# A change to a kernel

A Trainium2 kernel in raw Bass. Each change is traced through the code before it is run; then its result is given, and at the end why.

## The inputs

From the reference program:

~~~python
D_MODEL = 1024
BATCH = 1
SEQ = 256
DEPTH = 1
DEC_BATCH = 8
DEC_SEQ = 8
PAST_LEN = 2048
PAGE_SIZE = 128
D_SSM = D_MODEL // 2
SSM_GROUP = 16
N_GROUPS = D_SSM // SSM_GROUP
SSM_STATE = 64
ML_HEADS = 4
ML_DK = 128
ML_DV = 128
D_ML = ML_HEADS * ML_DV
ML_CHUNK = 64
N_EXPERTS = 32
TOP_K = 4
D_EXPERT = D_MODEL
SWIGLU_LIMIT = 7.0
SWIGLU_ALPHA = 1.702
MOE_BLOCK = 128
D_PLE = 256
RMS_EPS = 1e-6
D_IN = D_SSM + 4 * D_ML + 2 * ML_HEADS + 2 * D_MODEL
kernel_name = 'hybrid_s5_mlstm_moe_step'
~~~

The reference program's inputs, by name, type and shape:

~~~text
x_prompt: float32 [1, 256, 1024]
x_sample: float32 [8, 8, 1024]
p_prompt: float32 [1, 1, 256, 256]
p_sample: float32 [1, 8, 8, 256]
state_ssm_re: float32 [1, 8, 32, 64]
state_ssm_im: float32 [1, 8, 32, 64]
state_ml_c: float32 [1, 8, 4, 128, 128]
state_ml_n: float32 [1, 8, 4, 128]
state_ml_m: float32 [1, 8, 4]
g_mix: float32 [1, 1024]
w_in: float32 [1, 1024, 4616]
ssm_a_re: float32 [1, 32, 64]
ssm_a_im: float32 [1, 32, 64]
ssm_log_dt: float32 [1, 32]
ssm_b_re: float32 [1, 32, 64, 16]
ssm_b_im: float32 [1, 32, 64, 16]
ssm_c_re: float32 [1, 32, 16, 64]
ssm_c_im: float32 [1, 32, 16, 64]
ssm_d: float32 [1, 32, 16]
ssm_w_glu: float32 [1, 512, 512]
ssm_b_glu: float32 [1, 512]
ml_b_ig: float32 [1, 4]
ml_b_fg: float32 [1, 4]
w_ssm_up: float32 [1, 512, 1024]
w_ml_up: float32 [1, 512, 1024]
w_out: float32 [1, 1024, 1024]
g_ffn: float32 [1, 1024]
w_router: float32 [1, 1024, 32]
b_router: float32 [1, 32]
w_gate: float32 [1, 32, 1024, 1024]
b_gate: float32 [1, 32, 1024]
w_up: float32 [1, 32, 1024, 1024]
b_up: float32 [1, 32, 1024]
w_down: float32 [1, 32, 1024, 1024]
b_down: float32 [1, 32, 1024]
g_ple: float32 [1, 1024]
w_ple_gate: float32 [1, 1024, 1024]
w_ple_proj: float32 [1, 256, 1024]
g_final: float32 [1024]
~~~

## The kernel

This version passes the check below. Parts that the changes do not touch are left out, as marked.

~~~python
from contextlib import ExitStack
import concourse.bass as bass
from concourse import mybir
F32 = mybir.dt.float32
I32 = mybir.dt.int32
ALU = mybir.AluOpType
ACT = mybir.ActivationFunctionType
AX = mybir.AxisListType
P = 128
D = 1024
KD = D // P
NP_TOK, NB, LB = 256, 8, 8
NT = NP_TOK + NB * LB
TT = 3
TW = [128, 128, 64]
G, ST, GW = 32, 64, 16
NJ, NI = 4, 4
NK = NJ * NI
H = 4
NE = 32
SLOTS = 64
EXTRA = 20
NR = NE // 2
RING, SW = 12, 2048
ZT = 36
ZG = 6
ZU, ZQ, ZK, ZV, ZO, ZGS, ZGM = 0, 4, 8, 12, 16, 20, 28
EPS = 1e-6
KSCALE = float(P) ** -0.5
TWO_PI = 6.2831845
ROUND = 12582912.0
LIMIT, ALPHA = 7.0, 1.702
CONST = {}
_at = 0
for _name, _n in (("ident", P), ("ones", P), ("triu", P), ("slot", SLOTS), ("tloc", NT), ("amask", 448),
# ... lines 36 to 39 left out
CONST_W = _at
def hybrid_step(nc, t, o):
    ctx = ExitStack()
    with ctx:
        def sb(name, shape, dt=F32):
            return ctx.enter_context(nc.sbuf_tensor(name, shape, dt))
        def sem(name):
            return ctx.enter_context(nc.semaphore(name))
        bank = [ctx.enter_context(nc.psum_tensor(f"bank{i}", [P, 512], F32)) for i in range(8)]
# ... lines 49 to 53 left out
        BT = sb("BT", [P, 2, NJ, P])
        CT = sb("CT", [P, 2, NJ, P])
        rows = sb("rows", [P, 704])
# ... lines 57 to 60 left out
        def slot(s, n=SW):
            return ring[:, s * SW:s * SW + n]
        def c(name, n=None):
            a, b = CONST[name]
            return cst[:, a:b]
        def Z(n, m=1):
            return zT[:, n * NT:(n + m) * NT]
        def zz(a, n):
            return zT[:, a:a + n]
        ident = c("ident")
        ones = c("ones")
        x3 = xkv[:, :].rearrange("p (t d) -> p t d", t=TT)
        hn3 = hnT[:, :].rearrange("p (k n) -> p k n", k=KD)
        s5 = 6 * SW
        JW = NI * NT
        def S(n, w=JW):
            return ring[:, s5 + n:s5 + n + w]
# ... lines 78 to 87 left out
        def sm(w):
            at[0] += w
            return small[:, at[0] - w:at[0]]
        vec = sm(64)
        gpair = sm(16)
        V_LDT, V_ARE, V_AIM, V_GMIX, V_D, V_BGLU = 0, 16, 32, 48, 56, 60
        def v(off, n):
            return vec[:, off:off + n]
# ... lines 96 to 117 left out
        def M(a, n):
            return ring[:, ml + a:ml + a + n]
# ... lines 120 to 148 left out
        pproj = [CT[:, :].rearrange("p a j q -> p (a j q)"), zz(6400 + 1536, D), BT[:, :].rearrange("p a j q -> p (a j q)")]
        gfin = ring[:, 8 * SW:8 * SW + D]
        p_tok = zz(5632, TT * 256).rearrange("p (t d) -> p t d", t=TT)
        wpj = hrow[:, 0:2 * D].rearrange("p (k n) -> p k n", k=2)
        pT = hrow[:, 2 * D:2 * D + 2 * NT].rearrange("p (k n) -> p k n", k=2)
# ... lines 154 to 159 left out
        bt_full, wr_full, res_full, ple_full, gfin_full = (sem(n) for n in (
            "bt_full", "wr_full", "res_full", "ple_full", "gfin_full"))
        stored, stored_pool = sem("stored"), sem("stored_pool")
        sq_half, table_in = sem("sq_half"), sem("table_in")
        zeroed = sem("zeroed")
# ... lines 165 to 180 left out
        y_done, yd_ready, gelu_ready, glu_done, sgl_ready, ys_ready = (sem(n) for n in (
            "y_done", "yd_ready", "gelu_ready", "glu_done", "sgl_ready", "ys_ready"))
# ... lines 183 to 208 left out
            "hTt_done", "hT_ready", "pw_done", "pw_ready", "dn_done", "y_ready", "sc_done", "acc_add"))
        pj_done, pj_ready, pTt_done, pT_ready = (sem(n) for n in (
            "pj_done", "pj_ready", "pTt_done", "pT_ready"))
        shifted = sem("shifted")
        folded, unfolded = sem("folded"), sem("unfolded")
        rs_ready = sem("rs_ready")
        gt_done, gt_sig, fin_h, out_ready = sem("gt_done"), sem("gt_sig"), sem("fin_h"), sem("out_ready")
        block = ctx.enter_context(nc.Block())
        w_in = t["w_in"][0].rearrange("(k p) n -> p k n", p=P)
        def zcol(ch_):
            return 256 * ch_ if ch_ < 10 else 2568 + 256 * (ch_ - 10)
        def z_slot(ch_):
            i = ch_ if ch_ < 15 else ch_ + 3
            return i % ZG, i // ZG
        def wait_read(engine, s, n):
            if s % 4 == 2:
                engine.wait_ge((g_done, u_done, dn_done)[s // 4], n)
            else:
                engine.wait_ge(pair_free[s // 4], n)
        def w4(s):
            return ring[:, s * SW:(s + 2) * SW].rearrange("p (i n) -> p i n", i=4)
        def w3(s, k, n):
            return ring[:, s * SW:s * SW + k * n].rearrange("p (k n) -> p k n", k=k)
        wexp = [t[n][0].rearrange("e (t p i) n -> e t p i n", p=P, i=4) for n in ("w_gate", "w_up", "w_down")]
        def paired(x, j):
            return x[:, 512 * (j // 4) + j % 4:512 * (j // 4) + 512:4]
        USED0 = [5, 4, 4, 4, 3, 3, 0, 0, 1, 1, 1, 1]
        ZSTAGE = [range(6, 12), range(12, 18), range(18, 23), range(23, 28)]
        ZHEAD = [(29, 30), (31, 32), (33, 34), (35,)]
        GLU_BANK = [1, 5, 6, 0]
        PJ_BANK = [3, 6, 7]
        MID = NR // 2
        BU_BANK = [3, 4, 5, 6]
        def z_bank(n):
            return n % 3 if n < ZGM else 0
        WOUT = [10, 11, 8, 9]
        def rows256(name, i):
            return t[name][0, 256 * i:256 * i + 256].rearrange("(k p) n -> p k n", p=P)
        @block.sync
        def _(sp):
            xp = t["x_prompt"][0].rearrange("(t p) d -> p t d", p=P)
            xd = t["x_sample"].rearrange("b l d -> (b l) d")
            for tt in range(2):
                sp.dma_start(x3[:, tt, :], xp[:, tt, :]).then_inc(x_full[tt], 16)
            sp.dma_start(x3[0:64, 2, :], xd).then_inc(x_full[2], 16)
            sp.dma_start(cst[:, 0:P], t["cst"][:, 0:P]).then_inc(ident_full, 16)
            fl = "(a b) -> a b"
# ... lines 256 to 261 left out
            def load(s, src, k=2, n=D):
                sp.dma_start(w3(s, k, n), src).then_inc(slot_full[s], 16)
            def load_z(ch_):
                s, use = z_slot(ch_)
                if use:
                    sp.wait_ge(z_done, 2 * (ch_ - (ZG if ch_ < 15 else 3)) + 2)
                load(s, w_in[:, :, zcol(ch_):zcol(ch_) + 256], KD, 256)
# ... lines 269 to 293 left out
            def load_first(s):
                sp.dma_start(w4(s), wexp[s // 4][0, s % 4 // 2]).then_inc(slot_full[s], 16)
# ... lines 296 to 300 left out
            sp.dma_start(acc[0:64, 2, :], xd).then_inc(res_full, 16)
            sp.dma_start(p_tok[:, 0:2, :], t["p_prompt"][0, 0].rearrange("(t p) d -> p t d", p=P)).then_inc(ple_full, 16)
            sp.dma_start(p_tok[0:64, 2, :], t["p_sample"][0].rearrange("b l d -> (b l) d")).then_inc(ple_full, 16)
            sp.wait_ge(stored, 16 * H)
            for i in range(2, 4):
                load(WOUT[i], rows256("w_out", i))
            sp.wait_ge(zeroed, 7)
            sp.dma_start(yb[0:NE, :], t["b_down"][0]).then_inc(bt_full, 16)
            sp.wait_ge(z_done, ZT)
            sp.wait_ge(up_done, KD)
            for s in (4, 6):
                load_first(s)
            sp.dma_start(btab[0:NE, :], t["b_gate"][0]).then_inc(bt_full, 16)
            sp.dma_start(btab[NE:2 * NE, :], t["b_up"][0]).then_inc(bt_full, 16)
            sp.wait_ge(up_done, 2 * KD)
            sp.wait_ge(stored_pool, 16 * 9)
            sp.dma_start(wpj, rows256("w_ple_proj", 0)).then_inc(ple_full, 16)
            for s in (0, 2):
                load_first(s)
            sp.dma_start(wr_sb.rearrange("p (t i e) -> p t i e", t=2, i=4), t["w_router"][0].rearrange("(t p i) e -> p t i e", p=P, i=4)).then_inc(wr_full, 16)
            sp.wait_ge(out_done, 5)
            for s in (8, 10):
                load_first(s)
            def load_pass(e, n):
                for s in range(0, RING, 2):
                    wait_read(sp, s, n)
                    sp.dma_start(w4(s), wexp[s // 4][bass.ds(e, 1), s % 4 // 2].rearrange("a p i n -> (a p) i n")).then_inc(slot_full[s], 16)
# ... lines 328 to 351 left out
        def _(pool):
            ms_ = nc.gpsimd.memset
            ms_(xkv[64:128, 2 * D:3 * D], 0.0).then_inc(zeroed, 1)
            pool.wait_ge(zeroed, 1)
            ms_(rows[:, :], 0.0).then_inc(zeroed, 1)
            pool.wait_ge(zeroed, 2)
            ms_(hrow[0:H, 4 * 384:6 * 384], 0.0).then_inc(zeroed, 1)
            pool.wait_ge(zeroed, 3)
            pool.wait_ge(slot_full[1], 16)
            for n, name in enumerate(("ssm_b_re", "ssm_b_im")):
# ... lines 362 to 381 left out
            def spread_rows(h):
                row, dst, full = t["row_copy"][h:h + 1, :], rb2[h % 2], rb_full[h % 2]
                for d0, r0, n in ((0, 0, 256), (256, P, 192), (448, NT, 384)):
                    pool.dma_start(dst[:, d0:d0 + n], row[:, r0:r0 + n].to_broadcast([P, n])).then_inc(full, 16)
# ... lines 386 to 433 left out
        def _(act):
            a = nc.scalar.activation
            cnt = [0]
            def link(ins):
                cnt[0] += 1
                ins.then_inc(ach, 1)
                act.wait_ge(ach, cnt[0])
            def square(tt, src, scratch):
                a(scratch, src, ACT.Square, accum_out=rstd[:, tt:tt + 1]).then_inc(ssq_ready, 1)
            def sqrt(r, tt):
                act.wait_ge(sd_ready, 6 * r + 2 * tt + 1)
                a(rstd[:, tt:tt + 1], rstd[:, tt:tt + 1], ACT.Sqrt).then_inc(sd_ready, 1)
            def norm(r, tt, src, scratch):
                square(tt, src, scratch)
                sqrt(r, tt)
# ... lines 449 to 463 left out
            def z_evac(n):
                act.wait_ge(z_done, n + 1)
                a(Z(n), bank[z_bank(n)][:, 0:NT], ACT.Copy).then_inc(z_ready, 1)
            def bu_evac(j, part):
                if j:
                    act.wait_ge(rotin_done, j)
                for i in range(NI):
                    q = NI * part + i
                    act.wait_ge(bu_done, 8 * j + q + 1)
                    a((bu_r, bu_i)[part][:, i * NT:(i + 1) * NT], bank[BU_BANK[i]][:, 0:NT], ACT.Copy).then_inc(bu_ready, 1)
            def turns(j):
                F = tab[j % 2][1]
                for i in range(NI):
                    a(F[:, i * NT:i * NT + NT], c("tloc"), ACT.Copy, scale=fr[:, NI * j + i:NI * j + i + 1]).then_inc(fb_ready, 1)
            def sines(j):
                cos_, sin_ = tab[j % 2]
                act.wait_ge(fb_red, j + 1)
                a(cos_, sin_, ACT.Abs).then_inc(tab_ready, 1)
                a(sin_, sin_, ACT.Sin, scale=TWO_PI).then_inc(tab_ready, 1)
                act.wait_ge(tab_ready, 3 * j + 1)
                a(cos_, cos_, ACT.Sin, scale=-TWO_PI, bias=c("halfpi")).then_inc(tab_ready, 1)
            def gelu(j):
                act.wait_ge(yd_ready, j + 1)
                a(Z(ZU + j), Z(ZU + j), ACT.Gelu_apprx_tanh).then_inc(gelu_ready, 1)
# ... lines 488 to 502 left out
            for j in range(NJ):
# ... lines 504 to 509 left out
                for i in range(NI):
                    a(rho4[:, i * NT:i * NT + NT], c("start"), ACT.Copy, scale=mag[:, NI * j + i:NI * j + i + 1]).then_inc(rho_ready, 1)
                if j < NJ - 1:
                    turns(j + 1)
# ... lines 514 to 518 left out
                if j == 2:
                    act.wait_ge(row_ready, 1)
                    a(rows[0:H, NT:2 * NT], mm[:, 0:NT], ACT.Exp, scale=-1.0).then_inc(R_ready, 1)
                    a(rows[0:H, 2 * NT:2 * NT + 64], rows[0:H, 2 * NT:2 * NT + 64], ACT.Exp).then_inc(R_ready, 1)
                    a(wrow[:, 0:NT], wrow[:, 0:NT], ACT.Exp).then_inc(R_ready, 1)
                zn = ZSTAGE[j]
                for n in zn[:2]:
                    z_evac(n)
                if j == 2:
                    act.wait_ge(asT_done, 1)
                    a(asT[:, 0:12], bank[4][:, 0:12], ACT.Copy).then_inc(asT_ready, 1)
                    a(asT[:, 12:24], bank[4][:, 12:24], ACT.Copy, scale=KSCALE).then_inc(asT_ready, 1)
                if j < NJ - 1:
                    sines(j + 1)
                else:
                    act.wait_ge(asT_ready, 2)
                    act.wait_ge(zeroed, 6)
                    for g in range(2 * H):
                        h = g % H
                        act.wait_ge(kvT_done, g + 1)
                        for tt in range(TT):
# ... lines 540 to 544 left out
                            else:
                                a(v_tok[0:w, tt, h * P:h * P + P], src, ACT.Copy).then_inc(kv_ready, 1)
                for n in zn[2:-1]:
                    z_evac(n)
# ... lines 549 to 553 left out
            def decay_exp(h):
                act.wait_ge(em_ready, h + 1)
                et = et2[h % 2]
                for n, (c0, c1) in enumerate(((0, 256), (256, 384), (384, 448))):
                    a(et[:, c0:c1], et[:, c0:c1], ACT.Exp, bias=asT[:, n * H + h:n * H + h + 1]).then_inc(ex_ready, 1)
            act.wait_ge(rotout_done, 2 * NJ)
            decay_exp(0)
            gelu(NJ - 1)
            z_evac(ZGM)
            act.wait_ge(finT_done, 3)
            for n in range(3):
                rr = 128 if n < 2 else 32
                a(so[0:rr, 128 * n:128 * n + 128], bank[7][0:rr, 128 * n:128 * n + 128], ACT.Copy).then_inc(finT_ready, 1)
            for n in range(4):
                act.wait_ge(glu_done, n + 1)
                a(sgl[:, n * NT:n * NT + NT], bank[GLU_BANK[n]][:, 0:NT], ACT.Sigmoid, bias=v(V_BGLU + n, 1)).then_inc(sgl_ready, 1)
            act.wait_ge(z_ready, ZGM)
            a(Z(ZO, 4), Z(ZO, 4), ACT.Sigmoid).then_inc(g_sig, 1)
            a(Z(ZGS, 8), Z(ZGS, 8), ACT.Sigmoid).then_inc(g_sig, 1)
# ... lines 573 to 579 left out
                for n in ZHEAD[h]:
                    z_evac(n)
            act.wait_ge(z_ready, ZT)
            a(Z(ZGM, 8), Z(ZGM, 8), ACT.Sigmoid).then_inc(g_sig, 1)
            act.wait_ge(nT_done, 1)
            a(nT_rows[0:36, :], bank[4][0:36, 0:P], ACT.Copy).then_inc(nT_ready, 1)
            act.wait_ge(stored_pool, 16 * 9)
            for tt in range(TT):
                if tt == 2:
                    act.wait_ge(out_done, 5)
                    a(x3[0:64, 2, 512:1024], bank[4][64:128, :], ACT.Copy).then_inc(shifted, 1)
                act.wait_ge(h_ready, 2 * tt + 2)
                norm(1, tt, acc[:, tt, :], x3[:, tt, :])
            def gather_act(n):
                act.wait_ge(gath_done, n + 1)
                a(xs, bank[2][:, :], ACT.Copy).then_inc(xs_ready, 1)
            for k in range(2):
                act.wait_ge(pTt_done, k + 1)
                a(pT[:, k, :], bank[k][:, 0:NT], ACT.Copy).then_inc(pT_ready, 1)
            def pj_evac(n):
                w = TW[n // 2]
                act.wait_ge(pj_done, n + 1)
                a(pproj[n // 2][0:w, (n % 2) * 512:(n % 2) * 512 + 512], bank[PJ_BANK[n % 3]][0:w, :], ACT.Copy).then_inc(pj_ready, 1)
            act.wait_ge(rl_ready, 1)
            a(exw.rearrange("p t e -> p (t e)"), exw.rearrange("p t e -> p (t e)"), ACT.Exp).then_inc(rl_ready, 1)
            pj_evac(0)
            act.wait_ge(xn_ready, 2 * TT)
            act.wait_ge(xT_done, 6 + 2 * TT)
            a(acc[64:128, 2, 0:512], acc[0:64, 2, 512:1024], ACT.Copy).then_inc(folded, 1)
            gather_act(0)
            act.wait_ge(rl_done, TT)
            act.wait_ge(bt_full, 48)
            act.sem_inc(y_ready, 1)
            def experts_act(n):
                act.wait_ge(g_ready, n + 1)
                a(ms, mg, ACT.Sigmoid, scale=ALPHA).then_inc(s_ready, 1)
            def down_act(n):
                act.wait_ge(hTt_done, n + 1)
                a(hT, bank[3][:, :], ACT.Copy).then_inc(hT_ready, 1)
            def y_act(n, half):
                act.wait_ge(dn_done, n + 1)
                for hf in range(2):
                    a(yb[64 * half:64 * half + 64, 512 * hf:512 * hf + 512], bank[5][64 * hf:64 * hf + 64, :], ACT.Copy).then_inc(y_ready, 1)
            def pair_act(p):
                for half in range(2):
                    n = p * 2 + half
                    experts_act(n)
                    gather_act(n + 1)
                    down_act(n)
                    y_act(n, half)
            with act.Fori(0, MID) as p:
                pair_act(p)
            for n in range(1, 6):
                pj_evac(n)
            with act.Fori(MID, NR) as p:
                pair_act(p)
            act.wait_ge(cnt_ready, 1)
            extra = act.value_load(cnt_i[0:1, 0:1], min_val=0, max_val=EXTRA)
            with act.If(extra > 0):
# ... lines 639 to 643 left out
            for tt in range(TT):
                act.wait_ge(acc_add, extra * 5 + (5 * NR + 2 + min(2 * (tt + 1), 5)))
                if tt == 2:
                    a(acc[0:64, 2, 512:1024], acc[64:128, 2, 0:512], ACT.Copy).then_inc(folded, 1)
                    act.wait_ge(folded, 2)
                norm(2, tt, acc[:, tt, :], x3[:, tt, :])
            for n in range(4):
                tt = n // 2
                act.wait_ge(gt_done, n + 1)
                act.wait_ge(rs_ready, tt + 1)
                a(x3[:, tt, (n % 2) * 512:(n % 2) * 512 + 512], bank[4 + n][:, :], ACT.Sigmoid, scale=rstd[:, tt:tt + 1]).then_inc(gt_sig, 1)
            for tt in range(2):
                act.wait_ge(fin_h, 2 * tt + 2)
# ... lines 657 to 660 left out
            for hf in range(2):
                a(x3[0:64, 2, 512 * hf:512 * hf + 512], bank[4][64 * hf:64 * hf + 64, :], ACT.Sigmoid).then_inc(gt_sig, 1)
            a(ssq[0:1, 3:4], m09[0:1, 0:1], ACT.Sqrt).then_inc(table_in, 1)
            for hf in range(2):
                cs = slice(512 * hf, 512 * hf + 512)
                act.wait_ge(fin_h, 5 + hf)
                a(x3[0:64, 2, cs], acc[0:64, 2, cs], ACT.Square, accum_out=ssq2[0:64, hf:hf + 1]).then_inc(sq_half, 1)
            sqrt(3, 2)
        @block.vector
        def _(dve):
            V = nc.vector
            cnt = [0]
            def link(ins):
                cnt[0] += 1
                ins.then_inc(ch, 1)
                dve.wait_ge(ch, cnt[0])
            def root(r, tt):
                dve.wait_ge(ssq_ready, 3 * r + tt + 1)
                V.tensor_scalar(rstd[:, tt:tt + 1], rstd[:, tt:tt + 1], 1.0 / D, EPS, ALU.mult, ALU.add).then_inc(sd_ready, 1)
                dve.wait_ge(sd_ready, 6 * r + 2 * tt + 2)
                link(V.reciprocal(rstd[:, tt:tt + 1], rstd[:, tt:tt + 1]))
            def rms(r, tt, src):
                root(r, tt)
                V.tensor_scalar(x3[:, tt, :], src[:, tt, :], rstd[:, tt:tt + 1], None, ALU.mult).then_inc(xn_ready, 1)
            def hnT_evac(r, tt, gain):
                w = TW[tt]
                for b in range(2):
                    dve.wait_ge(xT_done, 6 * r + 2 * tt + b + 1)
                    V.tensor_tensor(hn3[:, 4 * b:4 * b + 4, tt * P:tt * P + w],
                                    bank[(2 * tt + b) % 4][:, :].rearrange("p (k n) -> p k n", k=4)[:, :, 0:w],
                                    gain[:, 4 * b:4 * b + 4].unsqueeze(2).to_broadcast([P, 4, w]), ALU.mult).then_inc(hnT_ready, 1)
            for tt in range(TT):
                rms(0, tt, x3)
            dve.wait_ge(vec_full, 16 * 6)
            V.tensor_copy(vec_rows[0:16, :].rearrange("p (g s) -> p g s", g=2),
                          ssq[0:16, 0:2].unsqueeze(2).to_broadcast([16, 2, ST])).then_inc(ldt_ready, 1)
            dve.wait_ge(vecT_done, 1)
            V.tensor_copy(vec, bank[4][:, 0:64]).then_inc(vec_ready, 1)
            dve.wait_ge(vec_ready, 1)
            for tt in range(TT):
                hnT_evac(0, tt, v(V_GMIX, 8))
            dve.wait_ge(par_act, 1)
            V.tensor_tensor(adr, v(V_ARE, 16), dt_, ALU.mult).then_inc(par_dve, 1)
# ... lines 704 to 727 left out
            def i3(x_):
                return x_.rearrange("p (i n) -> p i n", i=NI)
            s5n = [0]
            def s5link(ins):
                s5n[0] += 1
                ins.then_inc(s5d, 1)
                dve.wait_ge(s5d, s5n[0])
            def reduce_turns(j):
                tmp, F = tab[j % 2]
                dve.wait_ge(fb_ready, 4 * (j + 1))
                s5link(V.tensor_scalar(tmp, F, ROUND, ROUND, ALU.add, ALU.subtract))
                V.tensor_tensor(F, F, tmp, ALU.subtract).then_inc(fb_red, 1)
            reduce_turns(0)
            def k3(x_):
                return x_.rearrange("p (k h) -> p k h", k=NK)
            def bck(x_):
                return x_.unsqueeze(2).to_broadcast([P, NK, GW])
# ... lines 745 to 763 left out
            def bcb(x_):
                return x_.unsqueeze(1).to_broadcast([P, NB, NK])
# ... lines 766 to 837 left out
            def alink(ins):
                a_n[0] += 1
                ins.then_inc(att_d, 1)
                dve.wait_ge(att_d, a_n[0])
            def n0h(h):
                return n0T[:, 0:32].rearrange("p (b h) -> p b h", b=NB)[:, :, h:h + 1]
            def front(h):
                dve.wait_ge(rb_full[h % 2], 48 * (h // 2 + 1))
                if h >= 2:
                    dve.wait_ge(N_done, h - 1)
                V.tensor_tensor(et2[h % 2], rb2[h % 2][:, 0:448], c("amask"), ALU.add).then_inc(em_ready, 1)
                if h == 0:
                    dve.wait_ge(kv_ready, 3 * 2 * H)
                V.tensor_tensor(vx2[h % 2][0:64], v_tok[0:64, 2, h * P:h * P + P].unsqueeze(1).to_broadcast([64, NB // 2, P]),
                                c("seq4")[0:64, :].unsqueeze(2).to_broadcast([64, NB // 2, P]), ALU.mult).then_inc(vx_ready, 1)
                qw, qn = qw2[h % 2], qn2[h % 2]
                V.tensor_tensor(qw, Z(ZQ + h)[:, NP_TOK:NT], bc2[h % 2][:, NT:NT + 64], ALU.mult).then_inc(qw_ready, 1)
                dve.wait_ge(qw_ready, h + 1)
                V.tensor_tensor(qn.rearrange("p (b l) -> p b l", b=NB), qw.rearrange("p (b l) -> p b l", b=NB),
                                n0h(h).to_broadcast([P, NB, LB]), ALU.mult).then_inc(qn_ready, 1)
            def weigh_scores(h):
                dve.wait_ge(ex_ready, 3 * (h + 1))
                dve.wait_ge(S_done, h + 1)
                V.scalar_tensor_tensor(et2[h % 2], bank[3][:, 0:448], KSCALE, et2[h % 2], ALU.mult, ALU.mult).then_inc(P_ready, 1)
# ... lines 862 to 869 left out
            def gate_ssm(n):
                if n == 0:
                    dve.wait_ge(g_sig, 2)
                dve.wait_ge(up_done, n + 1)
                V.tensor_tensor(Z(ZGS + n), Z(ZGS + n), bank[1][:, 0:NT], ALU.mult).then_inc(up_dve, 1)
# ... lines 875 to 918 left out
            for tt in range(TT):
# ... lines 920 to 923 left out
                for hf in range(2):
                    dve.wait_ge(out_done, min(2 * tt + hf + 1, 5))
                    A = acc[0:w, tt, 512 * hf:512 * hf + 512]
# ... lines 927 to 946 left out
            def bce(x_):
                return x_.to_broadcast([P, TT, NE])
# ... lines 949 to 966 left out
            def p_evac(n):
                dve.wait_ge(pw_done, n + 1)
                V.tensor_copy(p_all, bank[4][:, 0:384]).then_inc(pw_ready, 1)
            def select(e):
                V.tensor_tensor(sel, c("slot").unsqueeze(1).unsqueeze(2).to_broadcast([P, TT, 2, SLOTS]),
                                rk[:, :, bass.ds(e, 2)].unsqueeze(3).to_broadcast([P, TT, 2, SLOTS]), ALU.is_equal).then_inc(sel_ready, 1)
            def select_extra(e):
                V.tensor_tensor(sel[:, :, 0, :], islot.unsqueeze(1).to_broadcast([P, TT, SLOTS]),
                                rk[:, :, bass.ds(e, 1)].to_broadcast([P, TT, SLOTS]), ALU.is_equal).then_inc(sel_ready, 1)
            def hot(e):
                V.tensor_copy(onehot, c("hot")[:, bass.ds(e, 1)].to_broadcast([P, SLOTS])).then_inc(oh_ready, 1)
            def weigh(weights, n):
                dve.wait_ge(sel_ready, n + 1)
                V.tensor_tensor(selw, sel, weights.to_broadcast([P, TT, 2, SLOTS]), ALU.mult).then_inc(selw_ready, 1)
            def x_evac(n):
                dve.wait_ge(xsT_done, n + 1)
                V.tensor_tensor(xsT.rearrange("p (j a s) -> p a j s", j=4, a=2),
                                bank[2][:, :].rearrange("p (j a s) -> p a j s", j=4, a=2),
                                gffn.rearrange("p (a j) -> p a j", a=2).unsqueeze(3).to_broadcast([P, 2, 4, SLOTS]),
                                ALU.mult).then_inc(xsT_ready, 1)
# ... lines 987 to 1018 left out
            def swiglu(n, pair_before=None):
                dve.wait_ge(g_done, n + 1)
                V.tensor_scalar(mg, bank[0][:, :], LIMIT, None, ALU.min).then_inc(g_ready, 1)
                if pair_before is not None:
                    accumulate(pair_before, range(4))
                dve.wait_ge(u_done, n + 1)
                V.tensor_scalar(mu, bank[1][:, :], LIMIT, -LIMIT, ALU.min, ALU.max).then_inc(u_ready, 1)
                dve.wait_ge(u_ready, n + 1)
                V.scalar_tensor_tensor(mu, mu, 1.0, mg, ALU.add, ALU.mult).then_inc(gu_ready, 1)
                dve.wait_ge(gu_ready, n + 1)
                dve.wait_ge(s_ready, n + 1)
                V.tensor_tensor(hb, mu, ms, ALU.mult).then_inc(hb_ready, 1)
            def accumulate(n, units=range(5)):
                for m in units:
                    tt, hf = m // 2, m % 2
                    dve.wait_ge(sc_done, n * 5 + m + 1)
                    A = acc[:, tt, 512 * hf:512 * hf + 512]
                    V.tensor_tensor(A, A, bank[6 + m % 2][:, :], ALU.add).then_inc(acc_add, 1)
# ... lines 1037 to 1074 left out
            def add_gated(tt):
                w = TW[tt]
                for hf in range(2):
                    cs = slice(512 * hf, 512 * hf + 512)
                    dve.wait_ge(gt_sig, 2 * tt + hf + 1)
                    link(V.tensor_tensor(x3[0:w, tt, cs], x3[0:w, tt, cs], pproj[tt][0:w, cs], ALU.mult))
                    V.tensor_tensor(acc[0:w, tt, cs], acc[0:w, tt, cs], x3[0:w, tt, cs], ALU.add).then_inc(fin_h, 1)
            add_gated(0)
            add_gated(1)
# ... lines 1084 to 1098 left out
        def _(pe):
            mm_, tr = nc.tensor.matmul, nc.tensor.transpose
            def transposes(r, tt, extra=None):
                raw = r == 2 and tt < 2 or r == 1 and tt == 2
                if r == 1 and tt == 2:
                    pe.wait_ge(h_ready, 6)
                elif r == 2 and tt < 2:
                    pe.wait_ge(acc_add, extra * 5 + (5 * NR + 2 + min(2 * (tt + 1), 5)))
                else:
                    pe.wait_ge(xn_ready, TT * r + tt + 1 if r < 2 else 2 * TT + 1)
                rows_ = acc if raw else x3
                for b in range(2):
                    if tt == 2:
                        pe.wait_ge(hnT_ready, 6 * r + b + 1)
                    for k in range(4):
                        kk = 4 * b + k
                        src = paired(rows_[:, tt, :], kk) if r else rows_[:, tt, kk * P:kk * P + P]
                        last = tr(bank[(2 * tt + b) % 4][:, k * P:k * P + P], src, ident)
                    last.then_inc(xT_done, 1)
            pe.wait_ge(ident_full, 16)
            for tt in range(2):
                transposes(0, tt)
            pe.wait_ge(ldt_ready, 1)
            tr(bank[4][:, 0:64], vec_rows[0:64, :], ident[0:64, 0:64]).then_inc(vecT_done, 1)
            transposes(0, 2)
            def z_tile(n, beside=None):
                (s, use), half = z_slot(n // 2), n % 2
                if half == 0:
                    pe.wait_ge(slot_full[s], 16 * (use + 1))
                if n > ZGM:
                    pe.wait_ge(z_ready, n)
                elif n >= 3:
                    pe.wait_ge(z_ready, n - 2)
                wz = w3(s, KD, 256)
                for k in range(KD):
                    last = mm_(bank[z_bank(n)][:, 0:NT], wz[:, k, half * P:half * P + P], hn3[:, k, :], start=k == 0, stop=k == KD - 1)
                    if beside:
                        beside(k)
                last.then_inc(z_done, 1)
# ... lines 1138 to 1152 left out
            tr(bank[7][:, P:2 * P], h0_rows_i, ident)
            tr(bank[7][:, 256:288], n_rows[0:32, :], ident[0:32, 0:32]).then_inc(stT_done, 1)
            def bu(j, part):
                if j or part:
                    pe.wait_ge(bu_ready, 8 * j + NI * part)
                for i in range(NI):
                    r = slice(32 * i, 32 * i + 32)
                    mm_(bank[BU_BANK[i]][:, 0:NT], BT[r, part, j, :], Z(ZU + j)[r, :],
                        start=True, stop=True).then_inc(bu_done, 1)
            def y(j):
                pe.wait_ge(rotout_done, 2 * j + 2)
                if j:
                    pe.wait_ge(yd_ready, j)
                for n, X in enumerate((XR, XI)):
                    for i in range(NI):
                        last = mm_(bank[7][32 * i:32 * i + 32, 0:NT], CT[:, n, j, 32 * i:32 * i + 32],
                                   X[:, i * NT:(i + 1) * NT], start=n == 0, stop=n == 1)
                last.then_inc(y_done, 1)
# ... lines 1171 to 1180 left out
            for j in range(NJ):
                for n in ZSTAGE[j][:2]:
                    z_tile(n)
                    if n == ZG:
                        pe.wait_ge(gpart_ready, 1)
                        mm_(bank[7][0:36, 0:NT], c("gsum"), gsum_in, start=True, stop=True).then_inc(gate_done, 1)
                if j == 1:
                    pe.wait_ge(gate_rows, 3)
# ... lines 1189 to 1216 left out
            def front(h):
                if h == 0:
                    pe.wait_ge(z_ready, ZGM)
                    pe.wait_ge(kv_ready, TT * 2 * H)
                else:
                    pe.wait_ge(P_ready, h)
                qT_, kT_ = Z(ZQ + h), Z(ZK + h)
                mm_(bank[3][:, 0:256], kT_[:, 0:128], qT_[:, 0:256], start=True, stop=True)
                mm_(bank[3][:, 256:384], kT_[:, 128:256], qT_[:, 128:256], start=True, stop=True)
                mm_(bank[3][:, 384:448], zT[:, (ZK + h) * NT + 256:(ZK + h) * NT + 384], qT_[:, 256:320], start=True, stop=True).then_inc(S_done, 1)
            def up(n, s, src, bank_):
                for k in range(4):
                    last = mm_(bank_[:, 0:NT], w3(s[k // 2], 2, D)[:, k % 2, n * P:n * P + P], Z(src + k), start=k == 0, stop=k == 3)
                last.then_inc(up_done, 1)
            front(0)
            y(NJ - 1)
            z_tile(ZGM)
            pe.wait_ge(fin_ready, 4 * NJ)
            pe.wait_ge(yd_ready, NJ)
            for n in range(2):
                tr(bank[7][:, n * P:n * P + P], fin_s[:, n * P:n * P + P], ident).then_inc(finT_done, 1)
            tr(bank[7][0:32, 2 * P:3 * P], fin_p, ident).then_inc(finT_done, 1)
            pe.wait_ge(gelu_ready, 4)
            pe.wait_ge(slot_full[3], 16 * 3)
            wg = w3(3, 4, 512)
            for n in range(4):
                if n == 3:
                    pe.wait_ge(z_ready, ZGM + 1)
                for k in range(4):
                    last = mm_(bank[GLU_BANK[n]][:, 0:NT], wg[:, k, n * P:n * P + P], Z(ZU + k), start=k == 0, stop=k == 3)
                last.then_inc(glu_done, 1)
            pe.wait_ge(sgl_ready, 4)
            for h in range(H):
                et, qw, qn = et2[h % 2], qw2[h % 2], qn2[h % 2]
                pe.wait_ge(P_ready, h + 1)
                pe.wait_ge(qn_ready, h + 1)
                if h:
                    pe.wait_ge(C_ready, h)
# ... lines 1255 to 1257 left out
                mm_(bD[:, 256:320], ones, et[:, 384:448], start=True, stop=False)
                mm_(bD[:, 256:320], ones, qn, start=False, stop=True).then_inc(den_done, 1)
                if h < H - 1:
                    front(h + 1)
                vh = [v_tok[:, tt, h * P:h * P + P] for tt in range(TT)]
                k2 = [kw_all[:, h * 384 + tt * P:h * 384 + tt * P + P] for tt in range(TT)]
                bN = bank[5]
                if h == 0:
                    pe.wait_ge(c0_full, 16 * H)
                else:
                    pe.wait_ge(cp_ready, h)
                    pe.wait_ge(C_half, h)
                mm_(bN[:, NT:NT + P], k2[0], vh[0], start=True, stop=False)
                mm_(bN[:, NT:NT + P], k2[1], vh[1], start=False, stop=True)
                mm_(bN[:, 448:456], k2[2], c("seqm"), start=True, stop=True)
# ... lines 1273 to 1277 left out
                def old_state(b):
                    ins = mm_(bN[:, 256 + LB * b:264 + LB * b], C0[:, h, b], qw[:, LB * b:LB * b + LB], start=False, stop=b == NB - 1)
                    if b == NB - 1:
                        ins.then_inc(N_done, 1)
# ... lines 1282 to 1293 left out
                for q in range(2):
                    r = slice(32 * q, 32 * q + 32)
                    mm_(bank[7 - q][:, :], k2[2][r, :], vx2[h % 2][r].rearrange("p b e -> p (b e)"), start=True, stop=True).then_inc(C_done, 1)
                for n in ZHEAD[h][1:]:
                    z_tile(n)
# ... lines 1299 to 1305 left out
            for n in range(KD):
                if n == 1:
                    pe.wait_ge(up_dve, KD)
                if n >= 4:
                    pe.wait_ge(up_dve, KD + n - 3)
                up(n, (3, 0), ZQ, bank[n % 4])
                if n == 3:
                    pe.wait_ge(cp_ready, H)
                    tr(bank[4][0:36, 0:P], n0T, ident).then_inc(nT_done, 1)
            pe.wait_ge(merged, KD)
            pe.wait_ge(nT_ready, 1)
            pe.wait_ge(cp_ready, H)
            wr3 = wr_sb.rearrange("p (k e) -> p k e", k=KD)
            def token_halves(n):
                return (n % 2,) if n < 4 else (0, 1)
            def half_bank(n, hf):
                return bank[4 + n % 4][:, :] if n < 4 else bank[4][64 * hf:64 * hf + 64, :]
            def out_tile(tt):
                for n in (2 * tt, 2 * tt + 1)[:2 if tt < 2 else 1]:
                    if n == 4:
                        pe.wait_ge(h_ready, 1)
                    for k in range(KD):
                        if n == 0 and k % 2 == 0:
                            pe.wait_ge(slot_full[WOUT[k // 2]], 16)
                        for hf in token_halves(n):
                            last = mm_(half_bank(n, hf), Z(ZGS + k)[:, tt * P:tt * P + TW[tt]],
                                       w3(WOUT[k // 2], 2, D)[:, k % 2, 512 * hf:512 * hf + 512], start=k == 0, stop=k == KD - 1)
                    last.then_inc(out_done, 1)
            def logits(tt):
                w = TW[tt]
                pe.wait_ge(hnT_ready, 6 + 2 * tt + 2)
                if tt == 0:
                    pe.wait_ge(wr_full, 16)
                    pe.wait_ge(h_ready, 3)
                elif tt == 2:
                    pe.wait_ge(h_ready, 4)
                for k in range(KD):
                    last = mm_(bank[6 + tt // 2][0:w, 32 * tt:32 * tt + 32], hn3[:, k, tt * P:tt * P + w], wr3[:, k, :], start=k == 0, stop=k == KD - 1)
                last.then_inc(rl_done, 1)
# ... lines 1345 to 1347 left out
            out_tile(2)
            transposes(1, 1)
            logits(0)
            transposes(1, 2)
            logits(1)
            logits(2)
            pe.wait_ge(ple_full, 32)
            for k in range(2):
                for tt in range(TT):
                    w = TW[tt]
                    last = tr(bank[k][:, tt * P:tt * P + w], p_tok[0:w, tt, k * P:k * P + P], ident[0:w, 0:w])
                last.then_inc(pTt_done, 1)
            def ple_proj(n):
                tt, hf = n // 2, n % 2
                w = TW[tt]
                for k in range(2):
                    if n == 0:
                        pe.wait_ge(pT_ready, k + 1)
                    last = mm_(bank[PJ_BANK[n % 3]][0:w, :], pT[:, k, tt * P:tt * P + w], wpj[:, k, 512 * hf:512 * hf + 512], start=k == 0, stop=k == 1)
                last.then_inc(pj_done, 1)
            pe.wait_ge(ple_full, 48)
            ple_proj(0)
            def ple_rest():
                pe.wait_ge(acc_add, 2 + 5 * MID)
                for n in range(1, 6):
                    if n >= 4:
                        pe.wait_ge(pj_ready, n - 2)
                    ple_proj(n)
                pe.wait_ge(pj_ready, 6)
            pe.wait_ge(mask_ready, 1)
            m96 = msk.rearrange("p t e -> p (t e)")
            mm_(bank[5][:, 0:96], c("triu"), m96, start=True, stop=False)
            mm_(bank[5][:, 32:96], ones, m96[:, 0:64], start=False, stop=False)
            mm_(bank[5][:, 64:96], ones, m96[:, 0:32], start=False, stop=True).then_inc(rank_done, 1)
            for s in range(TT):
                last = mm_(bank[7][:, 0:32], ones, m96[:, 32 * s:32 * s + 32], start=s == 0, stop=s == TT - 1)
            last.then_inc(rank_done, 1)
            def gather(chosen, half):
                pe.wait_ge(sel_ready, chosen)
                for tt in range(TT):
                    for hf in range(2):
                        last = mm_(bank[2][64 * hf:64 * hf + 64, :], sel[:, tt, half, :], x3[:, tt, 512 * hf:512 * hf + 512],
                                   start=tt == 0, stop=tt == TT - 1)
                last.then_inc(gath_done, 1)
            def gather_T(n):
                pe.wait_ge(xs_ready, n + 1)
                for j in range(4):
                    last = tr(bank[2][:, j * P:j * P + P], paired(xs, j), ident)
                last.then_inc(xsT_done, 1)
            def weights_T(n):
                pe.wait_ge(selw_ready, n + 1)
                for tt in range(TT):
                    last = tr(bank[4][:, tt * P:tt * P + P], selw[:, tt].rearrange("p a s -> p (a s)"), ident)
                last.then_inc(pw_done, 1)
            pe.wait_ge(xn_ready, 2 * TT)
            gather(1, 0)
            gather_T(0)
            pe.wait_ge(tab_made, 1)
            mm_(bank[6][:, 0:2 * EXTRA], ones, dtab, start=True, stop=True).then_inc(ob_done, 1)
            weights_T(0)
            pe.wait_ge(bt_full, 48)
            pe.wait_ge(pj_ready, 1)
            def project(n, s0, srcT, dst, done, biased):
                for k in range(KD):
                    s = s0 + k // 2
                    if k % 4 == 0:
                        pe.wait_ge(slot_full[s], n * 16 + 16 * (USED0[s] + 1))
                    for hf in range(2):
                        last = mm_(dst[64 * hf:64 * hf + 64, :], srcT[:, (k % 4) * P + 64 * (k // 4):(k % 4) * P + 64 * (k // 4) + 64],
                                   w3(s, 2, D)[:, k % 2, 512 * hf:512 * hf + 512], start=not biased and k == 0, stop=k == KD - 1)
                    if k % 4 == 3:
                        last.then_inc(pair_free[s // 4] if k < KD - 1 else done, 1)
            def scatter(n, evacuated):
                pe.wait_ge(y_ready, evacuated)
                pe.wait_ge(pw_ready, n + 1)
                for m in range(4):
                    tt, hf = m // 2, m % 2
                    pe.wait_ge(acc_add, n * 5 + max(m + 1, 2))
                    mm_(bank[6 + m % 2][:, :], p_all[:, tt * P:tt * P + P], yb[:, 512 * hf:512 * hf + 512], start=True, stop=True).then_inc(sc_done, 1)
            def scatter_last(n):
                pe.wait_ge(acc_add, n * 5 + 5)
                for hf in range(2):
                    last = mm_(bank[6][64 * hf:64 * hf + 64, :], p_all[:, 2 * P:2 * P + 64], yb[:, 512 * hf:512 * hf + 512], start=True, stop=True)
                last.then_inc(sc_done, 1)
            def gate_up(n, picked, pair_before=None):
                pe.wait_ge(xsT_ready, picked)
                pe.wait_ge(oh_ready, picked)
                for b in range(2):
                    r = slice(NE * b, NE * b + NE)
                    for hf in range(2):
                        mm_(bank[b][64 * hf:64 * hf + 64, :], onehot[r, :], btab[r, 512 * hf:512 * hf + 512], start=True, stop=False)
                project(n, 0, xsT, bank[0], g_done, True)
                if pair_before is not None:
                    scatter(pair_before, pair_before * 4 + 1)
                project(n, 4, xsT, bank[1], u_done, True)
            def hidden_T(n):
                pe.wait_ge(hb_ready, n + 1)
                for j in range(4):
                    last = tr(bank[3][:, j * P:j * P + P], paired(hb, j), ident)
                last.then_inc(hTt_done, 1)
            def down(n):
                pe.wait_ge(hT_ready, n + 1)
                project(n, 8, hT, bank[5], dn_done, False)
# ... lines 1451 to 1507 left out
    def put(name, a):
        c[:, CONST[name][0]:CONST[name][1]] = a
# ... lines 1510 to 1537 left out
_INS = ["x_prompt", "x_sample", "p_prompt", "p_sample", "state_ssm_re", "state_ssm_im", "state_ml_c", "state_ml_n",
# ... lines 1539 to 1542 left out
_OUTS = [("yp", (1, 256, 1024)), ("ys", (8, 8, 1024)), ("rp", (1, 1, 32, 64)), ("ip", (1, 1, 32, 64)),
         ("cp", (1, 1, 4, 128, 128)), ("np", (1, 1, 4, 128)), ("mp", (1, 1, 4)), ("rs", (1, 8, 32, 64)),
         ("is", (1, 8, 32, 64)), ("cs", (1, 8, 4, 128, 128)), ("ns", (1, 8, 4, 128)), ("ms", (1, 8, 4))]
def kernel(**inputs):
# ... lines 1547 to 1554 left out
    for name, a in arrays.items():
        t[name] = nc.dram_tensor("in_" + name, a.shape, mybir.dt.from_np(a.dtype), kind="ExternalInput").ap()
    for name, shape in _OUTS:
        o[name] = nc.dram_tensor("out_" + name, shape, F32, kind="ExternalOutput").ap()
    t["row_copy"] = nc.dram_tensor("row_copy", (H, 704), F32, kind="Internal").ap()
# ... lines 1560 to 1563 left out
~~~

## The check

Each version is built for the chip and then run in the instruction-level simulator with its race detector on. The run must end, and the outputs must be finite and agree with the reference within bounds. A version can fail by a data race, a semaphore race, a deadlock, NaN or inf, wrong values, a read of memory that it has not written, or a refusal by the build. The simulator fills memory that was never written with NaN and refuses most reads of bytes that still belong to an earlier tile.

## Change 1, to the kernel above

~~~diff
--- before.py
+++ after.py
@@ -26,6 +26,7 @@
 ZG = 6
 ZU, ZQ, ZK, ZV, ZO, ZGS, ZGM = 0, 4, 8, 12, 16, 20, 28
 EPS = 1e-6
+WARM = 10
 KSCALE = float(P) ** -0.5
 TWO_PI = 6.2831845
 ROUND = 12582912.0
@@ -235,8 +236,8 @@
         USED0 = [5, 4, 4, 4, 3, 3, 0, 0, 1, 1, 1, 1]
         ZSTAGE = [range(6, 12), range(12, 18), range(18, 23), range(23, 28)]
         ZHEAD = [(29, 30), (31, 32), (33, 34), (35,)]
-        GLU_BANK = [1, 5, 6, 0]
-        PJ_BANK = [3, 6, 7]
+        GLU_BANK = [6, 5, 0, 1]
+        PJ_BANK = [3, 0, 1, 3, 6, 7]
         MID = NR // 2
         BU_BANK = [3, 4, 5, 6]
         def z_bank(n):
@@ -558,8 +559,8 @@
                     a(et[:, c0:c1], et[:, c0:c1], ACT.Exp, bias=asT[:, n * H + h:n * H + h + 1]).then_inc(ex_ready, 1)
             act.wait_ge(rotout_done, 2 * NJ)
             decay_exp(0)
+            z_evac(ZGM)
             gelu(NJ - 1)
-            z_evac(ZGM)
             act.wait_ge(finT_done, 3)
             for n in range(3):
                 rr = 128 if n < 2 else 32
@@ -583,6 +584,9 @@
             a(Z(ZGM, 8), Z(ZGM, 8), ACT.Sigmoid).then_inc(g_sig, 1)
             act.wait_ge(nT_done, 1)
             a(nT_rows[0:36, :], bank[4][0:36, 0:P], ACT.Copy).then_inc(nT_ready, 1)
+            for k in range(2):
+                act.wait_ge(pTt_done, k + 1)
+                a(pT[:, k, :], bank[6 + k][:, 0:NT], ACT.Copy).then_inc(pT_ready, 1)
             act.wait_ge(stored_pool, 16 * 9)
             for tt in range(TT):
                 if tt == 2:
@@ -593,16 +597,15 @@
             def gather_act(n):
                 act.wait_ge(gath_done, n + 1)
                 a(xs, bank[2][:, :], ACT.Copy).then_inc(xs_ready, 1)
-            for k in range(2):
-                act.wait_ge(pTt_done, k + 1)
-                a(pT[:, k, :], bank[k][:, 0:NT], ACT.Copy).then_inc(pT_ready, 1)
             def pj_evac(n):
                 w = TW[n // 2]
                 act.wait_ge(pj_done, n + 1)
-                a(pproj[n // 2][0:w, (n % 2) * 512:(n % 2) * 512 + 512], bank[PJ_BANK[n % 3]][0:w, :], ACT.Copy).then_inc(pj_ready, 1)
+                a(pproj[n // 2][0:w, (n % 2) * 512:(n % 2) * 512 + 512], bank[PJ_BANK[n]][0:w, :], ACT.Copy).then_inc(pj_ready, 1)
+            pj_evac(0)
+            pj_evac(1)
             act.wait_ge(rl_ready, 1)
             a(exw.rearrange("p t e -> p (t e)"), exw.rearrange("p t e -> p (t e)"), ACT.Exp).then_inc(rl_ready, 1)
-            pj_evac(0)
+            pj_evac(2)
             act.wait_ge(xn_ready, 2 * TT)
             act.wait_ge(xT_done, 6 + 2 * TT)
             a(acc[64:128, 2, 0:512], acc[0:64, 2, 512:1024], ACT.Copy).then_inc(folded, 1)
@@ -629,7 +632,7 @@
                     y_act(n, half)
             with act.Fori(0, MID) as p:
                 pair_act(p)
-            for n in range(1, 6):
+            for n in range(3, 6):
                 pj_evac(n)
             with act.Fori(MID, NR) as p:
                 pair_act(p)
@@ -689,11 +692,12 @@
                     V.tensor_tensor(hn3[:, 4 * b:4 * b + 4, tt * P:tt * P + w],
                                     bank[(2 * tt + b) % 4][:, :].rearrange("p (k n) -> p k n", k=4)[:, :, 0:w],
                                     gain[:, 4 * b:4 * b + 4].unsqueeze(2).to_broadcast([P, 4, w]), ALU.mult).then_inc(hnT_ready, 1)
-            for tt in range(TT):
-                rms(0, tt, x3)
+            rms(0, 0, x3)
             dve.wait_ge(vec_full, 16 * 6)
             V.tensor_copy(vec_rows[0:16, :].rearrange("p (g s) -> p g s", g=2),
                           ssq[0:16, 0:2].unsqueeze(2).to_broadcast([16, 2, ST])).then_inc(ldt_ready, 1)
+            for tt in range(1, TT):
+                rms(0, tt, x3)
             dve.wait_ge(vecT_done, 1)
             V.tensor_copy(vec, bank[4][:, 0:64]).then_inc(vec_ready, 1)
             dve.wait_ge(vec_ready, 1)
@@ -1115,11 +1119,14 @@
                         src = paired(rows_[:, tt, :], kk) if r else rows_[:, tt, kk * P:kk * P + P]
                         last = tr(bank[(2 * tt + b) % 4][:, k * P:k * P + P], src, ident)
                     last.then_inc(xT_done, 1)
+            pe.wait_ge(zeroed, 2)
+            for _ in range(WARM):
+                mm_(bank[7][:, 0:P], rows[:, 0:P], rows[:, P:2 * P], start=True, stop=True)
             pe.wait_ge(ident_full, 16)
-            for tt in range(2):
-                transposes(0, tt)
+            transposes(0, 0)
             pe.wait_ge(ldt_ready, 1)
             tr(bank[4][:, 0:64], vec_rows[0:64, :], ident[0:64, 0:64]).then_inc(vecT_done, 1)
+            transposes(0, 1)
             transposes(0, 2)
             def z_tile(n, beside=None):
                 (s, use), half = z_slot(n // 2), n % 2
@@ -1229,8 +1236,8 @@
                     last = mm_(bank_[:, 0:NT], w3(s[k // 2], 2, D)[:, k % 2, n * P:n * P + P], Z(src + k), start=k == 0, stop=k == 3)
                 last.then_inc(up_done, 1)
             front(0)
+            z_tile(ZGM)
             y(NJ - 1)
-            z_tile(ZGM)
             pe.wait_ge(fin_ready, 4 * NJ)
             pe.wait_ge(yd_ready, NJ)
             for n in range(2):
@@ -1240,12 +1247,12 @@
             pe.wait_ge(slot_full[3], 16 * 3)
             wg = w3(3, 4, 512)
             for n in range(4):
-                if n == 3:
+                if n == 2:
                     pe.wait_ge(z_ready, ZGM + 1)
                 for k in range(4):
                     last = mm_(bank[GLU_BANK[n]][:, 0:NT], wg[:, k, n * P:n * P + P], Z(ZU + k), start=k == 0, stop=k == 3)
                 last.then_inc(glu_done, 1)
-            pe.wait_ge(sgl_ready, 4)
+            pe.wait_ge(sgl_ready, 1)
             for h in range(H):
                 et, qw, qn = et2[h % 2], qw2[h % 2], qn2[h % 2]
                 pe.wait_ge(P_ready, h + 1)
@@ -1263,6 +1270,7 @@
                 k2 = [kw_all[:, h * 384 + tt * P:h * 384 + tt * P + P] for tt in range(TT)]
                 bN = bank[5]
                 if h == 0:
+                    pe.wait_ge(sgl_ready, 3)
                     pe.wait_ge(c0_full, 16 * H)
                 else:
                     pe.wait_ge(cp_ready, h)
@@ -1312,6 +1320,12 @@
                 if n == 3:
                     pe.wait_ge(cp_ready, H)
                     tr(bank[4][0:36, 0:P], n0T, ident).then_inc(nT_done, 1)
+            pe.wait_ge(ple_full, 32)
+            for k in range(2):
+                for tt in range(TT):
+                    w = TW[tt]
+                    last = tr(bank[6 + k][:, tt * P:tt * P + w], p_tok[0:w, tt, k * P:k * P + P], ident[0:w, 0:w])
+                last.then_inc(pTt_done, 1)
             pe.wait_ge(merged, KD)
             pe.wait_ge(nT_ready, 1)
             pe.wait_ge(cp_ready, H)
@@ -1324,6 +1338,8 @@
                 for n in (2 * tt, 2 * tt + 1)[:2 if tt < 2 else 1]:
                     if n == 4:
                         pe.wait_ge(h_ready, 1)
+                    if n == 2:
+                        pe.wait_ge(pT_ready, 2)
                     for k in range(KD):
                         if n == 0 and k % 2 == 0:
                             pe.wait_ge(slot_full[WOUT[k // 2]], 16)
@@ -1351,27 +1367,18 @@
             transposes(1, 2)
             logits(1)
             logits(2)
-            pe.wait_ge(ple_full, 32)
-            for k in range(2):
-                for tt in range(TT):
-                    w = TW[tt]
-                    last = tr(bank[k][:, tt * P:tt * P + w], p_tok[0:w, tt, k * P:k * P + P], ident[0:w, 0:w])
-                last.then_inc(pTt_done, 1)
             def ple_proj(n):
                 tt, hf = n // 2, n % 2
                 w = TW[tt]
                 for k in range(2):
-                    if n == 0:
-                        pe.wait_ge(pT_ready, k + 1)
-                    last = mm_(bank[PJ_BANK[n % 3]][0:w, :], pT[:, k, tt * P:tt * P + w], wpj[:, k, 512 * hf:512 * hf + 512], start=k == 0, stop=k == 1)
+                    last = mm_(bank[PJ_BANK[n]][0:w, :], pT[:, k, tt * P:tt * P + w], wpj[:, k, 512 * hf:512 * hf + 512], start=k == 0, stop=k == 1)
                 last.then_inc(pj_done, 1)
             pe.wait_ge(ple_full, 48)
             ple_proj(0)
+            ple_proj(1)
             def ple_rest():
                 pe.wait_ge(acc_add, 2 + 5 * MID)
-                for n in range(1, 6):
-                    if n >= 4:
-                        pe.wait_ge(pj_ready, n - 2)
+                for n in range(3, 6):
                     ple_proj(n)
                 pe.wait_ge(pj_ready, 6)
             pe.wait_ge(mask_ready, 1)
@@ -1382,6 +1389,7 @@
             for s in range(TT):
                 last = mm_(bank[7][:, 0:32], ones, m96[:, 32 * s:32 * s + 32], start=s == 0, stop=s == TT - 1)
             last.then_inc(rank_done, 1)
+            ple_proj(2)
             def gather(chosen, half):
                 pe.wait_ge(sel_ready, chosen)
                 for tt in range(TT):
@@ -1406,7 +1414,7 @@
             mm_(bank[6][:, 0:2 * EXTRA], ones, dtab, start=True, stop=True).then_inc(ob_done, 1)
             weights_T(0)
             pe.wait_ge(bt_full, 48)
-            pe.wait_ge(pj_ready, 1)
+            pe.wait_ge(pj_ready, 3)
             def project(n, s0, srcT, dst, done, biased):
                 for k in range(KD):
                     s = s0 + k // 2
~~~

### Trace

1. The hunks, in order.
   - `WARM = 10`; `GLU_BANK` becomes [6, 5, 0, 1]; `PJ_BANK` becomes six entries, [3, 0, 1, 3, 6, 7].
   - ACT: `z_evac(ZGM)` moves before `gelu(NJ - 1)`. The two `pT` copies move ahead of the `stored_pool` wait and read banks 6 and 7. `pj_evac` 0, 1 and 2 run before the expert loop, 3 to 5 in the middle.
   - DVE: the `ldt_ready` copy moves between `rms(0, 0)` and `rms(0, 1)`.
   - PE: ten matmuls into bank 7 from `rows`; `vecT` transpose after `transposes(0, 0)`; `z_tile(28)` before `y(3)`; `sgl_ready` waits of 1 and 3 replace 4; `p_tok` transposes move before `out_tile`; `ple_proj` 0, 1, 2 early; `pj_ready` wait becomes 3.

2. Warm matmuls. Who writes `rows` first? Pool does `ms_(rows[:, :], 0.0).then_inc(zeroed, 1)` after its wait for 1, and PE waits `zeroed` 2. The third increment waits for 2, so 2 can only mean that both memsets are finished. Operands are fp32 SBUF, [128,128] each, and the output is 128 columns of bank 7. Its next printed writer is PE itself, and matmuls complete in program order. The printed later writers of `rows` follow gate results that come from later PE work. Closed for the printed lines.

3. Start on DVE. Does the moved copy form a cycle? `vec_full` 96 is a DMA count whose issue is left out, on which nothing can be concluded. PE does `transposes(0, 0)` (`xn_ready` 1), the vector transpose (`ldt_ready` 1), `transposes(0, 1)` (`xn_ready` 2), then tile 2 with `hnT_ready` 1 and 2. DVE does rms 0, copy, rms 1, rms 2, `vecT_done`, evacuation. No rms waits for PE, and the evacuations need `xT_done` 1 to 6, with the last two released by the first two. The `ch` links and `sd_ready` values 1 to 6 keep their order. No cycle.

4. `z_tile(28)` earlier. `z_bank(28)` is 0, last used by tile 27. Its own wait is `z_ready` 26, too weak alone; but `front(0)` before it waits `z_ready` ZGM = 28, so tile 27 is evacuated. The slot is `z_slot(14)` = (2, 2), wait 48. ACT: `rotout_done` 8, `decay_exp(0)`, `z_done` 29, then `gelu(3)`. PE reaches tile 28 without needing gelu. Then `y(3)` and `fin_ready` follow. `Z(28)` starts at column 8960; whether a temporary of the S5 stage lies there is in lines left out.

5. GLU banks. n=0 writes bank 6 and n=1 bank 5; the S5 evacuations of both were before `rotout_done` 8, awaited in `y(3)`. n=2 writes bank 0 and now has `if n == 2: pe.wait_ge(z_ready, ZGM + 1)`, so tile 28 is out. n=3 writes bank 1, free since `z_ready` 28.

6. The weaker `sgl_ready`. Value 1 frees bank 6, 2 bank 5, 3 bank 0. The numerator `bN` is bank 5, written after the wait for 3. `z_tile(29)` in bank 0 needs 3 as well. Which bank `bD` names is left out; `C_ready` stands before it for h > 0, which fits bank 6 or 7, both released by then. Bank 1 next takes `up` of the S5 path, whose moving operands are all four gated tiles; those need all four `sgl` results. The exact wait is left out.

7. `p_tok` transposes into banks 6 and 7. Is head 3's `C_done` data still there? Before them, `up(7)` waited `up_dve` KD + 4 = 12. Those mLSTM merges need the last Sigmoid of `Z(ZGM, 8)`, which ACT issues after all head work, and DVE issues them after its head work as far as visible. `ple_full` 32 is the two `p_tok` loads, issued before any printed wait on `out_done`; a wait ahead of them is left out. `out_tile` n=2 takes bank 6 after `pT_ready` 2, and n=3 takes bank 7 after it. ACT can reach the copies after `nT_done`, issued at n=3 of the ups. No cycle.

8. The destination of these copies. `pT` is `hrow` columns 2048 to 2688. Formerly `act.wait_ge(stored_pool, 16 * 9)` stood ahead of the copies; now it follows them. Does one of Pool's nine stores read `hrow` there? Sync waits the same 144 before writing `wpj` into columns 0 to 2048, so some stored source may be in `hrow`. Pool zeroes `hrow[0:H, 1536:2304]`, so gate rows live in 384-wide strips, and seven of them end at exactly 2688. Whether the store of m or n reads columns past 2048 is in the lines left out. If it does, no printed line orders the ACT write with the DMA read. The x3 writes of `norm` remain behind the wait. This question stays open.

9. Early projections. `logits(2)` has waited `hnT_ready` 12, so banks 0, 1 and 3 of the transposes are read out. Projections 0, 1, 2 use banks 3, 0, 1, and `pT_ready` 2 was taken in `out_tile`. Between them and the experts PE writes banks 5, 7, 2, 6, 4 only. Then `pe.wait_ge(pj_ready, 3)` precedes `gate_up` in banks 0 and 1.

10. ACT order there: `pj_evac` 0 and 1, `rl_ready` 1, Exp, `pj_evac(2)`. PE issues `ple_proj(2)` after `mask_ready`, which needs neither the Exp nor anything later on ACT that is printed. `gather_act(0)` comes afterwards. No cycle. `pproj[1]` is columns 7936 to 8960, the tail of the `ZGS` tiles; `out_tile(2)` read them earlier on PE, and `pj_done` 3 covers that. Other tenants are left out.

11. Middle. `acc_add` 2 + 40 shows that all scatters of the first half left banks 6 and 7. Bank 3 was read by the hT copy before `down` ran. Projections 3, 4, 5 take 3, 6, 7 once each, so dropping the reuse wait is sound; `pj_ready` 6 ends the function. Six evacuations are 1 + 1 + 1 + 3, matching.

12. Weighing. Every printed bank reuse, count and order closes. The riskiest new access is the `pT` write into `hrow` before `stored_pool` 144, which no printed line closes; a data race would be the first failure. The riskiest closed one is bank 0 for tile 28, closed by `pe.wait_ge(z_ready, ZGM)` in `front(0)`. With no fault on the printed lines, the forecast is a pass, at moderate confidence.

Verdict before the run: it passes the check (chance of passing: 66 in 100).

### Result

The version failed with a semaphore race.

~~~text
SemaphoreRace: SP (I-139) increments semaphore 130:ple_full from 32 to 48 and is not ordered after PE (I-2640)'s wait for it >= 32, which can be met by SP (I-124) (incremented it to 16), SP (I-125) (incremented it to 32) and also by SP (I-125) (incremented it to 32) and this update: on hardware the wait may pass after either.
~~~

## Trying a fix

SP raises `ple_full` by 16 for each half of `p_tok`, I-124 and I-125, and by 16 for `wpj`, I-139. PE's wait for 32, I-2640, is meant to count the two `p_tok` loads. The change moved that wait from after `logits(2)` to just after the last `up`. SP issues `wpj` after `up_done` 16 and `stored_pool` 144; neither shows that PE has passed the wait, nor that both `p_tok` loads are complete. Thus 16 from I-125 and 16 from `wpj` can also make 32. The repair can put the third increment after either the wait or both counted increments. A wait by SP for 32 supplies the latter, needs nothing from PE, and keeps the early transposes. The later wait for 48 counts all three loads.

~~~diff
--- before.py
+++ after.py
@@ -316,4 +316,5 @@
             sp.wait_ge(up_done, 2 * KD)
             sp.wait_ge(stored_pool, 16 * 9)
+            sp.wait_ge(ple_full, 32)
             sp.dma_start(wpj, rows256("w_ple_proj", 0)).then_inc(ple_full, 16)
             for s in (0, 2):
~~~

With the new wait, `wpj` is issued only after I-124 and I-125 have completed, so its increment cannot stand in for either. SP issued both loads earlier itself, so no cycle arises, and all totals stay. The open risk is trace step 8: ACT now writes `pT` into `hrow` before `stored_pool` 144, and a Pool store may still read those columns. That could show next; a pass is somewhat more likely. Chance of passing: 66 in 100.

The patched version passed the check.

The pass confirms that `sp.wait_ge(ple_full, 32)` removes the reported race and builds no deadlock; the patched version was not run on a chip. The patch cures the fault: `wpj` can no longer supply part of the counted 32. It gives up the freedom of SP to issue `wpj` and the loads after it while a `p_tok` load is still open. No early transpose or projection is taken back, and no hunk was tested alone.

## Why change 1 failed

The deciding rule concerns an increment that a wait for at least a count did not count. It is safe when it is ordered after that wait, or after the increments that the wait counted, and races when it is ordered after neither and can stand in for one that the wait counted. The Trainium skill's DMA page gives the physical side: completion is not FIFO per issuing engine, and loads in flight that share a semaphore can fill each other's count. On a chip the transposes could then read stale rows of `p_tok`, though the long gap makes it unlikely (not run).

Before the change, the wait stood behind `pe.wait_ge(wr_full, 16)` in `logits(0)`, and SP issues the `wr_sb` load after the `wpj` load. Likely the checker took that as ordering all three increments before the wait.

The trace in hindsight. Step 7 is where the fault was missed. It says "`ple_full` 32 is the two `p_tok` loads" and checks only that they are issued early. It assumed that a value names particular DMAs and never listed the third increment, `sp.dma_start(wpj, rows256("w_ple_proj", 0)).then_inc(ple_full, 16)`. Step 8 even examined the wait ahead of that load, but only for `hrow` bytes. Comparing `up_done` 16 with the new place of the wait, and looking for a wait by SP on the first two loads, would have shown it.

Step 8's open suspicion about `pT` and the Pool stores is untouched by the repair, and the patched version passed with that order as it was. Step 12's claim that every printed count and order closes was false.

To carry over. When a wait below a semaphore's final count moves, or an increment of that semaphore does, list every increment of the semaphore and check that each one the wait does not count is ordered after the wait or after all the increments that the wait counts, or cannot stand in for one that the wait counts. Where none of these holds, one cure is to supply one of the two orders or give the DMA load its own semaphore.
